# A change to a kernel

A Trainium2 kernel in raw Bass for eight cores. Each change is traced through the code before it is run; then its result is given, and at the end why.

## The inputs

From the reference program:

~~~python
D_MODEL = 1024
BATCH = 8
SEQ = 2048
DEPTH = 2
GRID_W = 64
CTX_LEN = 256
ROPE_THETA = 10000.0
EPS = 1e-6
Q_BLOCK = 128
MLA_HEADS = 8
MLA_Q_RANK = 256
MLA_KV_RANK = 128
MLA_NOPE = 64
MLA_ROPE = 32
MLA_V = 64
MLA_QK = MLA_NOPE + MLA_ROPE
NA_HEADS = 8
NA_HEAD_DIM = 64
NA_ROWS_MAX = 8
NA_COLS = 16
NA_DIM = NA_HEADS * NA_HEAD_DIM
GQA_HEADS = 8
GQA_KV_HEADS = 2
GQA_HEAD_DIM = 64
GQA_WINDOW = 128
DIFF_HEADS = 4
DIFF_HEAD_DIM = 64
FFN_HIDDEN = -(-8 * D_MODEL // (3 * 256)) * 256
EVEN_IN = [MLA_Q_RANK, MLA_KV_RANK, MLA_ROPE, NA_DIM, NA_DIM, NA_DIM]
EVEN_MIX = MLA_HEADS * MLA_V + NA_DIM
ODD_IN = [GQA_HEADS * GQA_HEAD_DIM, GQA_KV_HEADS * GQA_HEAD_DIM, GQA_KV_HEADS * GQA_HEAD_DIM,
          DIFF_HEADS * 2 * DIFF_HEAD_DIM, DIFF_HEADS * 2 * DIFF_HEAD_DIM, DIFF_HEADS * 2 * DIFF_HEAD_DIM]
ODD_MIX = GQA_HEADS * GQA_HEAD_DIM + DIFF_HEADS * 2 * DIFF_HEAD_DIM
def setup_inputs(seed: int = 0) -> dict:
    key = jax.random.key(seed)
    keys = list(jax.random.split(key, 48))
    def nrm(shape, s):
        return jax.random.normal(keys.pop(), shape, jnp.float32) * s
    def gain(n):
        return 1.0 + nrm((n,), 0.02)
    d = D_MODEL
    inp = {}
    inp['x'] = nrm((BATCH, SEQ, d), 1.0)
    inp['c'] = nrm((BATCH, d), 1.0)
    inp['ctx'] = nrm((BATCH, CTX_LEN, d), 1.0)
    inp['c_ctx'] = nrm((d,), 1.0)
    inp['l0_ada_w'] = nrm((d, 6 * d), 0.5 * d ** -0.5)
    inp['l0_ada_b'] = nrm((6 * d,), 0.02)
    inp['l0_norm1_g'] = gain(d)
    inp['l0_norm2_g'] = gain(d)
    inp['l0_w_in'] = nrm((d, sum(EVEN_IN)), d ** -0.5)
    inp['l0_mla_qa_g'] = gain(MLA_Q_RANK)
    inp['l0_mla_w_uq'] = nrm((MLA_Q_RANK, MLA_HEADS * MLA_QK), MLA_Q_RANK ** -0.5)
    inp['l0_mla_kva_g'] = gain(MLA_KV_RANK)
    inp['l0_mla_w_ukv'] = nrm((MLA_KV_RANK, MLA_HEADS * (MLA_NOPE + MLA_V)), MLA_KV_RANK ** -0.5)
    inp['l0_mla_qn_g'] = gain(MLA_QK)
    inp['l0_mla_kn_g'] = gain(MLA_QK)
    inp['l0_na_qn_g'] = gain(NA_HEAD_DIM)
    inp['l0_na_kn_g'] = gain(NA_HEAD_DIM)
    inp['l0_na_rpb'] = nrm((NA_HEADS, 2 * NA_ROWS_MAX - 1, 2 * NA_COLS - 1), 0.1)
    inp['l0_w_out'] = nrm((EVEN_MIX, d), EVEN_MIX ** -0.5)
    inp['l0_ffn_w_gate'] = nrm((d, FFN_HIDDEN), d ** -0.5)
    inp['l0_ffn_w_up'] = nrm((d, FFN_HIDDEN), d ** -0.5)
    inp['l0_ffn_w_down'] = nrm((FFN_HIDDEN, d), FFN_HIDDEN ** -0.5)
    inp['l1_ada_w'] = nrm((d, 6 * d), 0.5 * d ** -0.5)
    inp['l1_ada_b'] = nrm((6 * d,), 0.02)
    inp['l1_norm1_g'] = gain(d)
    inp['l1_norm2_g'] = gain(d)
    inp['l1_w_in'] = nrm((d, sum(ODD_IN)), d ** -0.5)
    inp['l1_gqa_qn_g'] = gain(GQA_HEAD_DIM)
    inp['l1_gqa_kn_g'] = gain(GQA_HEAD_DIM)
    inp['l1_gqa_sink'] = nrm((GQA_HEADS,), 0.5)
    inp['l1_diff_qn_g'] = gain(DIFF_HEAD_DIM)
    inp['l1_diff_kn_g'] = gain(DIFF_HEAD_DIM)
    inp['l1_diff_lq1'] = nrm((DIFF_HEAD_DIM,), 0.1)
    inp['l1_diff_lk1'] = nrm((DIFF_HEAD_DIM,), 0.1)
    inp['l1_diff_lq2'] = nrm((DIFF_HEAD_DIM,), 0.1)
    inp['l1_diff_lk2'] = nrm((DIFF_HEAD_DIM,), 0.1)
    inp['l1_diff_subln_g'] = gain(2 * DIFF_HEAD_DIM)
    inp['l1_w_out'] = nrm((ODD_MIX, d), ODD_MIX ** -0.5)
    inp['l1_ffn_w_gate'] = nrm((d, FFN_HIDDEN), d ** -0.5)
    inp['l1_ffn_w_up'] = nrm((d, FFN_HIDDEN), d ** -0.5)
    inp['l1_ffn_w_down'] = nrm((FFN_HIDDEN, d), FFN_HIDDEN ** -0.5)
    return inp
~~~

## The kernel

This version passes the check below. Parts that the changes do not touch are left out, as marked.

~~~python
import numpy as np
import concourse.bass as bass
import concourse.mybir as mybir
from concourse.bass_utils import run_bass_kernel_spmd
from concourse.alu_op_type import AluOpType as ALU
from contextlib import ExitStack
F32 = mybir.dt.float32
BF16 = mybir.dt.bfloat16
AF = mybir.ActivationFunctionType
AX = mybir.AxisListType
D = 1024
T = 2304
S = 2048
FH = 2816
NF = FH // 128
# ... lines 16 to 19 left out
CH = [(0, 512), (512, 512), (1024, 512), (1536, 512), (2048, 256)]
# ... lines 21 to 26 left out
NPC = _n
# ... lines 28 to 62 left out
class Sig:
# ... lines 64 to 69 left out
    def up(self, key):
        assert key not in self.now, key
        self.n += self.step
        self.now[key] = self.n
        return self.step
    def __getitem__(self, key):
        return 1 if self.told is None else self.told[key]
# ... lines 77 to 82 stand in the diff
    return CH[c][1] // 128
def roped(st, it):
# ... lines 85 to 106 left out
            w = [[('gv', c, t)] if t < ntile(c) else [] for t in range(4)]
# ... lines 108 to 125 left out
PR = {st: proj_rings(st) for st in ('P0a', 'P0b', 'P1')}
# ... lines 127 to 133 left out
    N = CH[c][1]
# ... lines 135 to 159 left out
def attn_steps(st):
    kinds = {'A0a': ['mla'], 'A0b': ['na'], 'A1': ['gqa', 'dif']}[st]
    steps, late = [], {}
# ... lines 163 to 165 left out
    todo = {}
# ... lines 167 to 189 left out
    if kinds[-1] == 'dif':
        c = ORD[st][-1]
        steps += [('nop', i) for i in range(6)] + [('sln', c, 3)] + [('nop', i) for i in range(6, 10)]
# ... lines 193 to 202 stand in the diff
    out = []
    for s in AT[st][0]:
# ... lines 205 to 207 left out
GI = {st: {g: i for i, g in enumerate(groups(st))} for st in AT}
# ... lines 209 to 211 left out
def program(told):
    nc = bass.Bass("TRN2", target_bir_lowering=False)
    es = ExitStack()
    def din(name, shape):
        return nc.dram_tensor(name, list(shape), F32, kind="ExternalInput").ap()
# ... lines 217 to 219 left out
    cs_d = {'P0a': din("cs0", [128, 2, S]), 'P1': din("cs1", [128, 2, S])}
# ... lines 221 to 224 left out
    wo_d = {l: din(f"wo{l}", [D, D]) for l in (0, 1)}
# ... lines 226 to 230 left out
    X = {n: nc.dram_tensor(n, [8, 128, T], F32).ap() for n in ('x_mid0', 'x_l1', 'x_mid1')}
    X['xin'], X['y'] = xin, y_out
    HD = {n: nc.dram_tensor('h_' + n, [8, 128, T], BF16).ap() for n in ('n10', 'n20', 'n11', 'n21')}
# ... lines 234 to 246 left out
    pb = [ps[:, b * 512:(b + 1) * 512] for b in range(8)]
    pair = [ps[:, s * 1024:(s + 1) * 1024].rearrange("p (a n) -> p a n", a=2) for s in range(2)]
    def at(kb, free, dt=BF16):
        n = int(np.prod(free)) * (2 if dt == F32 else 1)
        o = int(kb * 512)
        assert o + n <= ARN, (kb, free)
        a = arena[:, o:o + n]
        if dt == F32:
            a = a.bitcast(F32)
        if len(free) == 2:
            a = a.rearrange("p (a b) -> p a b", a=free[0])
        elif len(free) == 3:
            a = a.rearrange("p (a b c) -> p a b c", a=free[0], b=free[1])
        return a
    def pc(name, i=0, w=1):
        return pcol[:, PC[name] + i:PC[name] + i + w]
    def mt(name, rows=slice(0, 128)):
# ... lines 264 to 271 stand in the diff
    ebE = eb[:, 8 * 576:].rearrange("p (h n) -> p h n", h=8)
    PM = {
        'P0a': dict(wi=at(99, (8, 512)), wuq=at(107, (2, 768)), wukv=at(110, (1024,)), x=at(112, (8, 512), F32), xsq=at(128, (8, 512)),
                    h=[at(136 + 8 * i, (8, 512)) for i in range(2)], sq=[at(152 + i, (512,)) for i in range(6)],
                    qb=[at(158 + i, (512,)) for i in range(2)], sqkr=[at(160 + i, (512,)) for i in range(2)],
                    cqn=[at(162 + 2 * i, (2, 512)) for i in range(2)], ckvn=[at(166 + i, (512,)) for i in range(2)],
                    kro=[at(168 + 2 * i, (512,), F32) for i in range(2)], A=[at(172 + 2 * i, (512,), F32) for i in range(2)],
                    B=[at(176 + 2 * i, (512,), F32) for i in range(2)], R=[at(180 + 2 * i, (512,), F32) for i in range(4)],
# ... lines 280 to 290 stand in the diff
                    aw=[at(129 + 8 * i, (8, 512)) for i in range(3)]),
# ... lines 292 to 313 stand in the diff
        return sigs[name]
# ... lines 315 to 321 left out
    FULL = [sig(f'full{b}') for b in range(8)]
    FREE_A = [sig(f'free_a{b}') for b in range(8)]
    FREE_D = [sig(f'free_d{b}') for b in range(8)]
    END = {n: sig('end_' + n) for n in ('pe', 'act', 'dve', 'pool', 'sp')}
    WGT = {n: sig('w_' + n, 16) for n in ('wi', 'wuq', 'wukv', 'wo', 'wg0', 'wg1', 'wg2', 'wg3', 'wu0', 'wu1', 'wu2', 'wu3', 'wd')}
    XT = sig('xt', 16)
    CS = [sig(f'cs{i}', 16) for i in range(2)]
    HL = [sig(f'hl{i}', 16) for i in range(2)]
    HST = [sig(f'hst{i}', 16) for i in range(2)]
    XST = sig('xst', 16)
# ... lines 332 to 334 left out
    XSQ = sig('xsq')
# ... lines 336 to 338 left out
    NX = sig('nx')
# ... lines 340 to 343 left out
    PVD = sig('pvd')
# ... lines 345 to 351 left out
    HB = sig('hb')
    def freed(b, key):
# ... lines 354 to 364 stand in the diff
        i = ORD[st].index(c)
        return ORD[st][i - n] if i >= n else None
# ... lines 367 to 378 left out
        B = pv_bank(st, g)
# ... lines 380 to 383 left out
    def res_dn(st, c, d):
        b = 4 + d % 4
        return FREE_D[b].h, FREE_D[b][st, 'dn', c, d]
# ... lines 387 to 391 left out
        t0, N = CH[it[1]]
# ... lines 393 to 403 left out
    SLOT, PTS, PTP = {}, {}, {}
    for st_ in AT:
        n = 0
        att = []
# ... lines 408 to 417 left out
    def has_mask(s):
# ... lines 419 to 424 stand in the diff
        s = 1 if c == 4 else 0
        o = 0 if n == 1 else 24
        return (lambda b: modA[l, n][:, b, s:s + 1]), (lambda b: mod[l][:, o + b, s:s + 1]), MODS[l, n]
    def pe(e):
        held = {}
        def fill(banks, key):
            seen = []
            for b in banks:
                if b in held and held[b] not in seen:
                    seen.append(held[b])
                    e.wait_ge(*freed(*held[b]))
                held[b] = (banks[0], key)
        def project(st, it):
# ... lines 438 to 446 left out
            if kind in ('cq', 'ckv', 'kr'):
                col = {'cq': 128 * it[2], 'ckv': 256, 'kr': 384}[kind]
# ... lines 449 to 455 stand in the diff
                e.wait_ge(*fin_of(st, ('cq', c, 0)))
# ... lines 457 to 459 left out
            elif kind == 'kn':
                e.wait_ge(WGT['wukv'].h, WGT['wukv'][st])
                e.wait_ge(*fin_of(st, ('ckv', c, 0)))
                ins = e.matmul(pb[b][:, 0:N], m['wukv'][:, it[2] * 128:(it[2] + 1) * 128], m['ckvn'][sl][:, 0:N], start=True, stop=True)
            elif kind == 'v' and st == 'P0a':
                e.wait_ge(WGT['wukv'].h, WGT['wukv'][st])
                e.wait_ge(*fin_of(st, ('ckv', c, 0)))
                ins = e.matmul(pb[b], m['ckvn'][sl][:, it[2] * 128:(it[2] + 1) * 128], m['wukv'][:, 512:1024], start=True, stop=True)
            else:
                e.wait_ge(WGT['wi'].h, WGT['wi'][st])
                e.wait_ge(HL[sl].h, HL[sl][st, c])
# ... lines 471 to 480 stand in the diff
            kind, c = it[0], it[1]
            N = CH[c][1]
# ... lines 483 to 577 left out
        def values(st, s):
# ... lines 579 to 595 left out
            for j in range(2):
# ... lines 597 to 602 left out
                ins = e.matmul(pb[B + j][:, lo:hi], lhs, P[:, j, 0:hi - lo], start=(i == 0), stop=last)
            if kind == 'dif':
# ... lines 605 to 618 stand in the diff
                if st == 'P0a':
# ... lines 620 to 624 left out
                for i in range(len(seq) + 2):
                    if i < len(seq):
# ... lines 627 to 632 stand in the diff
                    scores(st, steps[k])
                    if k >= 3:
                        values(st, steps[k - 3])
            else:
                l = int(st[1])
                m = FM[l]
                for ci, c in enumerate(ORD[st]):
# ... lines 640 to 643 left out
                    for f in range(NF):
                        gi = min(f // 6, 3)
                        fo = (f - FG[gi][0]) * 128
                        for w, b in (('wg', f % 2 * 2), ('wu', f % 2 * 2 + 1)):
                            fill((b,), (st, c, f))
                            e.wait_ge(WGT[f'{w}{gi}'].h, WGT[f'{w}{gi}'][st])
# ... lines 650 to 657 stand in the diff
                        fill((b,), (st, 'dn', c, d))
# ... lines 659 to 669 stand in the diff
            kind, c = it[0], it[1]
# ... lines 671 to 778 left out
        def subln(st, c, h):
# ... lines 780 to 784 left out
            e.wait_ge(FULL[b].h, FULL[b][key])
# ... lines 786 to 795 stand in the diff
            e.activation(R[:, 0:N], R[:, 0:N], AF.Exp, scale=-0.5).then_inc(RS.h, RS.up((st, 'res', c)))
        e.wait_ge(CONST.h, CONST['pcol'])
        e.activation(cTb[:], pc('cv', 0, 16), AF.Silu).then_inc(CT.h, CT.up('c'))
        e.activation(es_sink[:], pc('sink', 0, 4), AF.Exp).then_inc(LAMA.h, LAMA.up('sink'))
        e.wait_ge(LAMD.h, LAMD['dot'])
        e.activation(lamt[:, 2:4], lamt[:, 0:2], AF.Exp).then_inc(LAMA.h, LAMA.up('lam'))
        for ph, st in enumerate(PHASES):
            begin(e, 'act', ph)
            if st[0] == 'P':
                seq = PR[st]['seq']
                for i in range(len(seq) + 2):
                    if i < len(seq):
# ... lines 808 to 813 stand in the diff
                        e.activation(eb[:, j * 1472:(j + 1) * 1472], PM[st]['tab'][j % 2], AF.Exp).then_inc(TABE.h, TABE.up(j))
            elif st[0] == 'A':
# ... lines 816 to 818 left out
                for k in range(len(steps)):
# ... lines 820 to 822 left out
                    for what in late.get(k - 5, []):
                        if what[1] == 'dif':
                            g = what[1:]
                            e.wait_ge(DIF.h, DIF[(st,) + g, 'o'])
                            if g[1] or g[2]:
                                pk = (st, 'sln', g[1], g[2] - 1) if g[2] else (st, 'sln', g[1] - 1, 3)
                                b = 2 * SLOT[pk]
                                e.wait_ge(FULL[b].h, FULL[b][pk])
                            e.activation(m['sqo'], m['dn'][:, 0, :], AF.Square).then_inc(SQO.h, SQO.up((st,) + g))
                    if k >= 1 and steps[k - 1][0] == 'sln':
                        subln(st, *steps[k - 1][1:])
# ... lines 834 to 840 stand in the diff
                        if j == 0 and before(st, c, 1) is not None:
                            p = before(st, c, 1)
                            e.wait_ge(HST[slot_of(st, p)].h, HST[slot_of(st, p)][st, p])
                        e.wait_ge(*res_op(st, c, j))
                        e.activation(m['h2'][:, 2 * j:2 * j + 2, 0:N], m['x'][:, 2 * j:2 * j + 2, 0:N], AF.Square).then_inc(XSQ.h, XSQ.up((st, c, j)))
            else:
                l = int(st[1])
                m = FM[l]
                for ci, c in enumerate(ORD[st]):
                    N = CH[c][1]
                    p = before(st, c, 1)
                    for f in range(NF):
# ... lines 853 to 855 left out
                        elif p is not None:
# ... lines 857 to 874 stand in the diff
            kind, c = it[0], it[1]
# ... lines 876 to 889 left out
            else:
                i, pv = r['A'][it]
                out, g = m['A'][i], 'qnr' if kind == 'qr' else HDOUT[it[2]][1]
                if pv and kind == 'qr':
                    e.wait_ge(PF.h, PF[st, 'qn', pv[1], 2 * pv[2] + 1])
                elif pv:
                    e.wait_ge(*fin_of(st, pv))
            if ro:
                e.wait_ge(QB.h, QB[q])
                e.wait_ge(CS[sl].h, CS[sl][st, c])
                ins = stt(out[:, 0:N], pb[b][:, 0:N], pc(g), m['cs'][sl][:, 0, 0:N], ALU.mult, ALU.mult)
            else:
                e.wait_ge(SQ.h, SQ[q])
                ins = e.tensor_scalar(out[:, 0:N], pb[b][:, 0:N], pc(g), None, ALU.mult)
            ins.then_inc(FREE_D[b].h, FREE_D[b].up(q))
        def rope_sin(st, it):
# ... lines 906 to 911 left out
            i, pv = PR[st]['B'][it]
            if pv:
                e.wait_ge(PC_.h, PC_[(st,) + pv])
            e.wait_ge(FULL[7].h, FULL[7][q, 'rot'])
            e.tensor_tensor(m['B'][i][:, 0:N], pb[7][:, 0:N], m['cs'][slot_of(st, c)][:, 1, 0:N], ALU.mult).then_inc(FREE_D[7].h, FREE_D[7].up((q, 'rot')))
        def finish(st, it):
            kind, c = it[0], it[1]
            r = PR[st]
            if it not in r['ss']:
                return
            t0, N = CH[c]
# ... lines 923 to 957 left out
                e.tensor_tensor(hd_out(it), m['A'][r['A'][it][0]][:, 0:N], R[:, 0:N], ALU.mult).then_inc(FIN.h, FIN.up(q))
# ... lines 959 to 1044 left out
            return stt(x[:, d, 0:N], pb[b][:, 0:N], mod[l][:, (16 if n == 1 else 40) + d, (1 if c == 4 else 0):(2 if c == 4 else 1)], x[:, d, 0:N], ALU.mult, ALU.add)
        def stream_norm(st, c, blocks, m):
# ... lines 1047 to 1057 stand in the diff
        for j in range(2):
            ins = e.tensor_tensor(lw[:, j * 64:(j + 1) * 64], pc('lam', 128 * j, 64), pc('lam', 128 * j + 64, 64), ALU.mult)
        ins.then_inc(LAMD.h, LAMD.up('prod'))
        e.wait_ge(LAMD.h, LAMD['prod'])
        e.tensor_reduce(lamt[:, 0:2], lw[:, 0:128].rearrange("p (a b) -> p a b", a=2), AX.X, ALU.add).then_inc(LAMD.h, LAMD.up('dot'))
# ... lines 1063 to 1067 left out
        for ph, st in enumerate(PHASES):
            begin(e, 'dve', ph)
            if st[0] == 'P':
# ... lines 1071 to 1074 left out
                for i in range(len(seq) + 3):
                    if i < len(seq):
                        rope_cos(st, seq[i])
                    if 2 <= i < len(seq) + 2:
# ... lines 1079 to 1084 stand in the diff
                l = 0 if st == 'A0b' else 1
                e.wait_ge(LAMD.h, LAMD['lam'])
# ... lines 1087 to 1107 left out
            else:
                l = int(st[1])
                m = FM[l]
                for ci, c in enumerate(ORD[st]):
                    N = CH[c][1]
                    p = before(st, c, 1)
                    for f in range(NF):
                        b = f % 2 * 2 + 1
                        if f == 0 and p is not None:
# ... lines 1117 to 1133 stand in the diff
            if mine:
# ... lines 1135 to 1149 left out
            e.tensor_tensor(a[:, 0:N], a[:, 0:N], m['B'][PR[st]['B'][it][0]][:, 0:N], ALU.add).then_inc(PC_.h, PC_.up(q))
# ... lines 1151 to 1187 left out
        def stream_shift(st, c, blocks, m, h):
            N = CH[c][1]
            _, Bc, ready = mods(st, c)
            for b in blocks:
                e.wait_ge(NX.h, NX[st, c, b])
# ... lines 1193 to 1199 stand in the diff
                e.dma_start(out=aw[:, k, :], in_=src[:, k, :]).then_inc(AW[i].h, AW[i].up((l, s) if k == 7 else (l, s, k)))
        def ffn_weights(l, names, wd):
            wgs = {'wg': wg_d, 'wu': wu_d}
            for w, gi in names:
                f0, n = FG[gi]
                weights(FM[l][w][gi], wgs[w][l].rearrange("(k p) n -> p k n", p=128)[:, :, f0 * 128:(f0 + n) * 128], f'{w}{gi}', f'F{l}', 8)
            if wd:
                weights(FM[l]['wd'], wd_d[l].rearrange("(f p) n -> p f n", p=128), 'wd', f'F{l}', NF)
        e.dma_start(out=mats[:], in_=mats_d).then_inc(MATS.h, MATS.up('mats'))
        for ph, st in enumerate(PHASES):
            begin(e, 'pool', ph)
            win = {l: win_d[l].rearrange("(k p) n -> p k n", p=128) for l in (0, 1)}
            if st == 'P0a':
                for s in range(4):
                    ada(0, s, aw0[s], s)
                weights(PM[st]['wi'], win[0][:, :, 0:512], 'wi', st, 8)
# ... lines 1216 to 1222 stand in the diff
                seq = PR[st]['seq']
                for i in range(len(seq) + 3):
                    if 2 <= i < len(seq) + 2:
# ... lines 1226 to 1231 stand in the diff
                    if n >= 3:
                        key = (st, 'ada') + slabs[n - 3]
                        e.wait_ge(FULL[2 * SLOT[key]].h, FULL[2 * SLOT[key]][key])
# ... lines 1235 to 1238 left out
            elif st[0] == 'A':
# ... lines 1240 to 1245 stand in the diff
                    if s[0] == 'nss':
                        c = s[1]
                        p = before(st, c, 1)
# ... lines 1249 to 1265 stand in the diff
            return src.rearrange("k p t -> p k t")[:, b0:b1, t0:t0 + N]
        def load_x(st, c, x, src):
            e.dma_start(out=x[:, :, 0:CH[c][1]], in_=chunk(src, c)).then_inc(XT.h, XT.up((st, c)))
        def load_h(st, c, h, src):
            sl = slot_of(st, c)
            e.dma_start(out=h[sl][:, :, 0:CH[c][1]], in_=chunk(src, c)).then_inc(HL[sl].h, HL[sl].up((st, c)))
        def store_h(st, c, h, dst):
            sl = slot_of(st, c)
            e.dma_start(out=chunk(dst, c), in_=h[:, :, 0:CH[c][1]]).then_inc(HST[sl].h, HST[sl].up((st, c)))
        def load_cs(st, c):
            if c == 4:
                return
            t0, N = CH[c]
            sl = slot_of(st, c)
            c2 = before(st, c)
            if c2 is not None and c2 < 4:
                lr = [it for it in PR[st]['seq'] if it[1] == c2 and roped(st, it)][-1]
                e.wait_ge(FREE_D[7].h, FREE_D[7][(st,) + lr, 'rot'])
            e.dma_start(out=PM[st]['cs'][sl][:, :, 0:N], in_=cs_d[st][:, :, t0:t0 + N]).then_inc(CS[sl].h, CS[sl].up((st, c)))
        e.dma_start(out=pcol[:], in_=pcol_d).then_inc(CONST.h, CONST.up('pcol'))
        for ph, st in enumerate(PHASES):
            begin(e, 'sp', ph)
            o = ORD[st]
# ... lines 1289 to 1301 left out
            elif st[0] == 'P':
# ... lines 1303 to 1305 left out
                for k, c in enumerate(o):
# ... lines 1307 to 1313 left out
                    if c2 is not None:
# ... lines 1315 to 1322 stand in the diff
                src, dst, hd = (xin, X['x_mid0'], HD['n20']) if st == 'A0b' else (X['x_l1'], X['x_mid1'], HD['n21'])
                for c in o:
                    p = before(st, c, 1)
                    if p is not None:
# ... lines 1327 to 1370 stand in the diff
            block.scalar(act)
# ... lines 1372 to 1385 left out
    pc = np.zeros((128, NPC), np.float32)
# ... lines 1387 to 1441 left out
~~~

## The check

Each version is built for the chip and then run in the instruction-level simulator with its race detector on. The run must end, and the outputs must be finite and agree with the reference within bounds. A version can fail by a data race, a semaphore race, a deadlock, NaN or inf, wrong values, a read of memory that it has not written, or a refusal by the build. The simulator fills memory that was never written with NaN and refuses most reads of bytes that still belong to an earlier tile. The race detector takes semaphore waits and drains, with what follows from them, as order. Queue order serves between TensorE's matmuls and transposes, except in the row-tile case below; on another engine it does not order a compute instruction's write after an earlier compute instruction's read, whatever the distance. It also counts as data races, when nothing orders them, two engines on one PSUM bank and 32-partition quadrant, reads included; two matmuls from different row tiles of one tiling mode into one bank and quadrant; and two Pool instructions in which different Q7 cores both read or both write the same 16 partitions, the cores being counted from each operand's start partition. A wait on an engine's compute instruction covers its earlier compute instructions. Most reads of SBUF or PSUM bytes last written under another tensor's name are refused, padding included.

## Change 1, to the kernel above

~~~diff
--- before.py
+++ after.py
@@ -77,6 +77,7 @@
 def ring(items, n, base=0):
     return {it: (base + i % n, items[i - n] if i >= n else None) for i, it in enumerate(items)}
 PHASES = ['P0a', 'A0a', 'P0b', 'A0b', 'F0', 'P1', 'A1', 'F1']
+FLOW = ('F0', 'P1', 'F1')
 ORD = {'P0a': [4, 0, 1, 2, 3], 'P0b': [4, 0, 1, 2, 3], 'P1': [4, 0, 1, 2, 3], 'A0a': [4, 0, 1, 2, 3], 'A0b': [4, 0, 1, 2, 3],
        'F0': [0, 4, 1, 2, 3], 'A1': [0, 1, 2, 3], 'F1': [0, 1, 2, 3]}
 def ntile(c):
@@ -193,10 +194,9 @@
     else:
         steps += [('nop', i) for i in range(5)]
     for k in sorted(todo):
-        if todo[k][0][0] == 'nss':
-            steps += [('nop', 20 + i) for i in range(4)]
-        steps += todo[k]
-    steps += [('nop', 30 + i) for i in range(8)]
+        if todo[k][0][0] == 'op':
+            steps += todo[k]
+    steps += [('nop', 30 + i) for i in range(4)]
     return steps, late
 AT = {st: attn_steps(st) for st in ('A0a', 'A0b', 'A1')}
 def groups(st):
@@ -264,8 +264,8 @@
         return mats[rows, MT[name]:MT[name] + 128]
     q0, k0, vv = at(0, (8, S + 256)), at(36, (8, T)), at(72, (18, 4, 192))
     nk, nq, nv = at(0, (4, T)), at(18, (4, T)), at(36, (18, 4, 192))
-    gq, gk, gv = at(36, (4, S)), at(52, (T,)), at(57, (18, 192))
-    dq, dk, dv = at(64, (4, S)), at(80, (4, T)), at(98, (18, 512))
+    gq, gk, gv = at(13.5, (4, S)), at(45.5, (T,)), at(125, (18, 192))
+    dq, dk, dv = at(29.5, (4, S)), at(99, (4, T)), at(171.5, (18, 512))
     mixA = at(99, (4, T))
     eb = at(125, (8 * 1472,))
     ebI = eb[:, 0:8 * 576].rearrange("p (h n) -> p h n", h=8)
@@ -280,11 +280,13 @@
                     cs=[at(188 + 4 * i, (2, 512), F32) for i in range(2)]),
         'P0b': dict(wi=at(153, (8, 1536)), h=[at(63 + 8 * i, (8, 512)) for i in range(2)], sq=[at(79 + i, (512,)) for i in range(6)],
                     R=[at(85 + 2 * i, (512,), F32) for i in range(4)], tab=[at(93, (1472,), F32), at(117, (1472,), F32)]),
-        'P1': dict(wi=at(0, (8, 2304)), h=[at(116 + 8 * i, (8, 512)) for i in range(2)], sq=[at(132 + i, (512,)) for i in range(6)],
-                   qb=[at(138 + i, (512,)) for i in range(2)], R=[at(140 + 2 * i, (512,), F32) for i in range(4)],
-                   A=[at(148 + 2 * i, (512,), F32) for i in range(5)], B=[at(158 + 2 * i, (512,), F32) for i in range(2)],
-                   cs=[at(178 + 4 * i, (2, 512), F32) for i in range(2)]),
+        'P1': dict(wi=[at(149 + 4.5 * k, (2304,)) for k in range(5)] + [at(4.5 * k, (2304,)) for k in range(3)],
+                   h=[at(56 + 8 * i, (8, 512)) for i in range(2)], sq=[at(50 + i, (512,)) for i in range(6)],
+                   qb=[at(146 + i, (512,)) for i in range(2)], R=[at(72 + 2 * i, (512,), F32) for i in range(4)],
+                   A=[at(132 + 2 * i, (512,), F32) for i in range(5)], B=[at(142 + 2 * i, (512,), F32) for i in range(2)],
+                   cs=[at(199, (2, 512), F32), at(83, (2, 512), F32)]),
     }
+    PM['P0a']['wi'], PM['P0b']['wi'] = ([PM[n]['wi'][:, k, :] for k in range(8)] for n in ('P0a', 'P0b'))
     aw0 = [at(36 + 8 * i, (8, 512)) for i in range(4)]
     AM = {
         'A0a': dict(PT=[at(a, (2, 512)) for a in (117, 119, 121, 123, 193, 195)], rc=[at(125 + 2 * i, (512,), F32) for i in range(2)],
@@ -292,22 +294,26 @@
         'A0b': dict(PT=[at(a, (2, 512)) for a in (63, 65, 67, 69, 173, 175)], mixB=[at(71 + 4 * i, (4, 512)) for i in range(2)],
                     rc=[at(79 + 2 * i, (512,), F32) for i in range(2)], x=at(83, (8, 512), F32), h2=at(117, (8, 512)),
                     tmp=[at(193 + 2 * i, (512,), F32) for i in range(2)], R=at(197, (512,), F32), wo=at(177, (8, 1024))),
-        'A1': dict(PT=[at(a, (2, 512)) for a in (116, 118, 120, 122, 194, 196)], mixB=[at(124 + 4 * i, (4, 512)) for i in range(2)],
-                   rc=[at(132 + 2 * i, (512,), F32) for i in range(2)], dl=at(136, (2, 512), F32), dn=at(140, (2, 512), F32),
-                   sqo=at(144, (512,)), Rs=at(145, (512,), F32), x=at(178, (8, 512), F32), h2=at(147, (8, 512)),
-                   tmp=[at(155 + 2 * i, (512,), F32) for i in range(2)], R=at(159, (512,), F32), wo=at(162, (8, 1024))),
+        'A1': dict(PT=[at(a, (2, 512)) for a in (117, 119, 121, 123, 198, 200)], mixB=[at(4 * i, (4, 512)) for i in range(2)],
+                   rc=[at(8 + 2 * i, (512,), F32) for i in range(2)], dl=at(190, (2, 512), F32), dn=at(194, (2, 512), F32),
+                   sqo=at(170, (512,)), Rs=at(168, (512,), F32), x=at(50, (8, 512), F32), h2=at(66, (8, 512)),
+                   tmp=[at(74 + 2 * i, (512,), F32) for i in range(2)], R=at(78, (512,), F32), wo=at(80, (8, 1024))),
     }
     def ffn_w(kg, ku):
         return [at(a, (8, n * 128)) for a, (_, n) in zip(kg, FG)], [at(a, (8, n * 128)) for a, (_, n) in zip(ku, FG)]
+    def parts(free, *pieces):
+        kb = free / 512
+        return [at(a + kb * i, (free,)) for a, n in pieces for i in range(n)]
     FM = {
-        0: dict(wd=at(64, (NF, 1024)), act=at(108, (NF, 512)), h=[at(130 + 8 * i, (8, 512)) for i in range(2)],
-                sg=[at(146 + i, (512,)) for i in range(2)], x=at(173, (8, 512), F32), hn=at(189, (8, 512)), R=at(197, (512,), F32),
-                tmp=[at(199 + 2 * i, (512,), F32) for i in range(2)]),
-        1: dict(wd=at(88, (NF, 1024)), act=at(132, (NF, 512)), h=[at(154 + 8 * i, (8, 512)) for i in range(2)],
-                sg=[at(170 + i, (512,)) for i in range(2)], x=at(173, (8, 512), F32)),
+        0: dict(wd=parts(1024, (99, 9), (177, 8), (79, 2), (199, 2), (173, 1)), act=parts(512, (133, 15), (72, 7)),
+                h=[at(56 + 8 * i, (8, 512)) for i in range(2)], sg=[at(175 + i, (512,)) for i in range(2)],
+                x=AM['A0b']['x'], hn=AM['A0b']['h2'], R=AM['A0b']['R'], tmp=AM['A0b']['tmp']),
+        1: dict(wd=parts(1024, (0, 6), (14, 7), (80, 9)), act=parts(512, (192, 11), (127, 5), (168, 3), (28, 1), (98, 1), (12, 1)),
+                h=[at(119, (8, 512)), at(184, (8, 512))], sg=[at(171, (512,)), at(29, (512,))],
+                x=AM['A1']['x'], hn=AM['A1']['h2'], R=AM['A1']['R'], tmp=AM['A1']['tmp']),
     }
-    FM[0]['wg'], FM[0]['wu'] = ffn_w((149, 0, 24, 48), (161, 12, 36, 56))
-    FM[1]['wg'], FM[1]['wu'] = ffn_w((0, 24, 48, 72), (12, 36, 60, 80))
+    FM[0]['wg'], FM[0]['wu'] = ffn_w((149, 0, 24, 48), (161, 12, 36, 125))
+    FM[1]['wg'], FM[1]['wu'] = ffn_w((132, 156, 30, 111), (144, 99, 172, 42))
     sigs = {}
     def sig(name, step=1):
         sigs[name] = Sig(nc, told, name, step)
@@ -354,11 +360,14 @@
         f = FREE_D[b] if told and key in FREE_D[b].told else FREE_A[b]
         return f.h, f[key]
     def begin(e, me, ph):
-        if ph == 0:
+        if ph == 0 or PHASES[ph] in FLOW:
             return
         for n in END:
             if n != me:
                 e.wait_ge(END[n].h, END[n][ph - 1])
+    def end(e, me, ph):
+        if ph + 1 == len(PHASES) or PHASES[ph + 1] not in FLOW:
+            e.drain().then_inc(END[me].h, END[me].up(ph))
     def slot_of(st, c):
         return ORD[st].index(c) % 2
     def before(st, c, n=2):
@@ -419,6 +428,13 @@
         return s[0] == 'att' and s[1] in ('na', 'gqa') and len(units(s[1], s[2])[s[4]][3]) > 0
     def prev_c(st, c, n=1):
         return before(st, c, n)
+    def prior(st, c):
+        p = before(st, c, 1)
+        if p is not None:
+            return st, p
+        if st in ('F0', 'F1'):
+            return ('A0b', ORD['A0b'][-1]) if st == 'F0' else ('A1', ORD['A1'][-1])
+        return None
     NX_OF = {'A0b': ('n20', 0, 2), 'A1': ('n21', 1, 2), 'F0': ('n11', 1, 1), 'P0a': ('n10', 0, 1)}
     def mods(st, c):
         _, l, n = NX_OF[st]
@@ -449,7 +465,7 @@
                 e.wait_ge(WGT['wi'].h, WGT['wi'][st])
                 e.wait_ge(H.h, H[st, c])
                 for k in range(8):
-                    ins = e.matmul(pb[b][:, 0:N], m['wi'][:, k, col:col + 128], m['h'][sl][:, k, 0:N], start=(k == 0), stop=(k == 7))
+                    ins = e.matmul(pb[b][:, 0:N], m['wi'][k][:, col:col + 128], m['h'][sl][:, k, 0:N], start=(k == 0), stop=(k == 7))
             elif kind in ('qr', 'qn'):
                 col = 512 + it[2] * 128 if kind == 'qr' else it[2] * 128
                 e.wait_ge(WGT['wuq'].h, WGT['wuq'][st])
@@ -471,10 +487,10 @@
                 for k in range(8):
                     if kind == 'hd':
                         col = HDOUT[it[2]][2] + it[3] * 128
-                        ins = e.matmul(pb[b][:, 0:N], m['wi'][:, k, col:col + 128], m['h'][sl][:, k, 0:N], start=(k == 0), stop=(k == 7))
+                        ins = e.matmul(pb[b][:, 0:N], m['wi'][k][:, col:col + 128], m['h'][sl][:, k, 0:N], start=(k == 0), stop=(k == 7))
                     else:
                         col, w = VCOL[st, kind]
-                        ins = e.matmul(pb[b][:, 0:w], m['h'][sl][:, k, it[2] * 128:(it[2] + 1) * 128], m['wi'][:, k, col:col + w],
+                        ins = e.matmul(pb[b][:, 0:w], m['h'][sl][:, k, it[2] * 128:(it[2] + 1) * 128], m['wi'][k][:, col:col + w],
                                        start=(k == 0), stop=(k == 7))
             ins.then_inc(FULL[b].h, FULL[b].up(q))
         def sums(st, it):
@@ -605,14 +621,13 @@
                 for j in range(2):
                     ins = e.matmul(pb[6 + j][:, lo:hi], mt('one'), P[:, j, 0:hi - lo], start=(i == 0), stop=last)
             ins.then_inc(PVD.h, PVD.up(key))
-        def norm_sum(l, c):
+        def norm_sum(st, c, b, h):
             N = CH[c][1]
-            st = f'F{l}'
-            fill((4,), (st, 'nss', c))
-            e.wait_ge(XSQ.h, XSQ[st, c, 7])
+            fill((b,), (st, 'nss', c))
+            e.wait_ge(XSQ.h, XSQ[st, c, 7 if st[0] == 'F' else 3])
             for k in range(8):
-                ins = e.matmul(pb[4][:, 0:N], mt('one'), FM[l]['hn'][:, k, 0:N], start=(k == 0), stop=(k == 7))
-            ins.then_inc(FULL[4].h, FULL[4].up((st, 'nss', c)))
+                ins = e.matmul(pb[b][:, 0:N], mt('one'), h[:, k, 0:N], start=(k == 0), stop=(k == 7))
+            ins.then_inc(FULL[b].h, FULL[b].up((st, 'nss', c)))
         for ph, st in enumerate(PHASES):
             begin(e, 'pe', ph)
             if st[0] == 'P':
@@ -627,6 +642,8 @@
                         project(st, seq[i])
                     if i >= 2:
                         sums(st, seq[i - 2])
+                    if st == 'P1' and i == 4:
+                        norm_sum('F0', ORD['F0'][-1], 7, FM[0]['hn'])
             elif st[0] == 'A':
                 steps = AT[st][0]
                 for k in range(len(steps)):
@@ -650,8 +667,8 @@
                             for k in range(8):
                                 ins = e.matmul(pb[b][:, 0:N], m[w][gi][:, k, fo:fo + 128], h[:, k, 0:N], start=(k == 0), stop=(k == 7))
                             ins.then_inc(FULL[b].h, FULL[b].up((st, c, f)))
-                        if f == 4 and ci and l == 0:
-                            norm_sum(l, ORD[st][ci - 1])
+                        if f == 4 and (ci == 0 or l == 0):
+                            norm_sum(*prior(st, c), 4, m['hn'])
                     e.wait_ge(WGT['wd'].h, WGT['wd'][st])
                     for d in range(8):
                         b = 4 + d % 4
@@ -659,11 +676,9 @@
                         for f in range(NF):
                             if d == 0:
                                 e.wait_ge(*hidden(st, c, f))
-                            ins = e.matmul(pb[b][:, 0:N], m['wd'][:, f, d * 128:(d + 1) * 128], m['act'][:, f, 0:N], start=(f == 0), stop=(f == NF - 1))
+                            ins = e.matmul(pb[b][:, 0:N], m['wd'][f][:, d * 128:(d + 1) * 128], m['act'][f][:, 0:N], start=(f == 0), stop=(f == NF - 1))
                         ins.then_inc(FULL[b].h, FULL[b].up((st, 'dn', c, d)))
-                if l == 0:
-                    norm_sum(l, ORD[st][-1])
-            e.drain().then_inc(END['pe'].h, END['pe'].up(ph))
+            end(e, 'pe', ph)
     SSN = {'nrm': D, 'cq': 256, 'ckv': 128, 'qn': 96, 'kn': 96, 'hd': 64}
     def act(e):
         def squares(st, it):
@@ -786,10 +801,11 @@
             e.activation(m['Rs'], pb[b], AF.Ln, bias=EPS, scale=1.0 / 128).then_inc(FREE_A[b].h, FREE_A[b].up(key))
             e.wait_ge(FREE_A[b].h, FREE_A[b][key])
             e.activation(m['Rs'], m['Rs'], AF.Exp, scale=-0.5).then_inc(RS.h, RS.up(key))
-        def stream_root(st, c, b, key, R, prev):
+        def stream_root(st, c, b, key, R):
             N = CH[c][1]
-            if prev is not None:
-                e.wait_ge(NX.h, NX[st, prev, 7])
+            pv = prior(st, c)
+            if pv:
+                e.wait_ge(NX.h, NX[pv + (7,)])
             e.wait_ge(FULL[b].h, FULL[b][key])
             e.activation(R[:, 0:N], pb[b][:, 0:N], AF.Ln, bias=EPS, scale=1.0 / D).then_inc(FREE_A[b].h, FREE_A[b].up(key))
             e.wait_ge(FREE_A[b].h, FREE_A[b][key])
@@ -808,6 +824,9 @@
                         squares(st, seq[i])
                     if i >= 2:
                         roots(st, seq[i - 2])
+                    if st == 'P1' and i == 6:
+                        c = ORD['F0'][-1]
+                        stream_root('F0', c, 7, ('F0', 'nss', c), FM[0]['R'])
                     if st == 'P0b' and i % 5 == 4 and i // 5 < 8:
                         j = i // 5
                         e.wait_ge(TAB[j % 2].h, TAB[j % 2][j])
@@ -834,7 +853,7 @@
                     if k >= 1 and steps[k - 1][0] == 'nss':
                         c = steps[k - 1][1]
                         key = (st, 'nss', c)
-                        stream_root(st, c, 2 * SLOT[key], key, m['R'], before(st, c, 1))
+                        stream_root(st, c, 2 * SLOT[key], key, m['R'])
                     if k >= 2 and steps[k - 2][0] == 'op':
                         _, c, j = steps[k - 2]
                         N = CH[c][1]
@@ -857,18 +876,16 @@
                             e.wait_ge(*hidden(st, p, NF - 2 + f))
                         e.wait_ge(FULL[b].h, FULL[b][st, c, f])
                         e.activation(m['sg'][f % 2][:, 0:N], pb[b][:, 0:N], AF.Silu).then_inc(FREE_A[b].h, FREE_A[b].up((st, c, f)))
-                        if f == 5 and p is not None and l == 0:
-                            stream_root(st, p, 4, (st, 'nss', p), m['R'], before(st, p, 1))
+                        if f == 5 and (ci == 0 or l == 0):
+                            ps_, pc_ = prior(st, c)
+                            stream_root(ps_, pc_, 4, (ps_, 'nss', pc_), m['R'])
                     if l == 0:
-                        if p is not None:
-                            e.wait_ge(HST[slot_of(st, p)].h, HST[slot_of(st, p)][st, p])
+                        ps_, pc_ = prior(st, c)
+                        e.wait_ge(HST[slot_of(ps_, pc_)].h, HST[slot_of(ps_, pc_)][ps_, pc_])
                         for d in range(8):
                             e.wait_ge(*res_dn(st, c, d))
                             e.activation(m['hn'][:, d, 0:N], m['x'][:, d, 0:N], AF.Square).then_inc(XSQ.h, XSQ.up((st, c, d)))
-                if l == 0:
-                    c = ORD[st][-1]
-                    stream_root(st, c, 4, (st, 'nss', c), m['R'], before(st, c, 1))
-            e.drain().then_inc(END['act'].h, END['act'].up(ph))
+            end(e, 'act', ph)
     def dve(e):
         stt = e.scalar_tensor_tensor
         def rope_cos(st, it):
@@ -1047,11 +1064,12 @@
             N = CH[c][1]
             A, _, ready = mods(st, c)
             e.wait_ge(RS.h, RS[st, 'res', c])
+            pv = prior(st, c)
             for b in blocks:
-                n = ORD[st].index(c) * 8 + b
-                if n >= 2:
-                    pk = (st, c, b - 2) if b >= 2 else (st, before(st, c, 1), 6 + b)
-                    e.wait_ge(HB.h, HB[pk])
+                if b >= 2:
+                    e.wait_ge(HB.h, HB[st, c, b - 2])
+                elif pv:
+                    e.wait_ge(HB.h, HB[pv + (6 + b,)])
                 stt(m['tmp'][b % 2][:, 0:N], m['x'][:, b, 0:N], A(b), m['R'][:, 0:N], ALU.mult, ALU.mult).then_inc(NX.h, NX.up((st, c, b)))
         e.wait_ge(CONST.h, CONST['pcol'])
         lw = at(198, (128,), F32)
@@ -1079,6 +1097,8 @@
                         rope_sin(st, seq[i - 2])
                     if i >= 3:
                         finish(st, seq[i - 3])
+                    if st == 'P1' and 7 <= i < 11:
+                        stream_norm('F0', ORD['F0'][-1], (2 * i - 14, 2 * i - 13), FM[0])
             elif st[0] == 'A':
                 steps, late = AT[st]
                 m = AM[st]
@@ -1117,17 +1137,15 @@
                             e.wait_ge(FULL[7].h, FULL[7][st, 'dn', p, 7])
                         e.wait_ge(FREE_A[b - 1].h, FREE_A[b - 1][st, c, f])
                         e.wait_ge(FULL[b].h, FULL[b][st, c, f])
-                        e.tensor_tensor(m['act'][:, f, 0:N], pb[b][:, 0:N], m['sg'][f % 2][:, 0:N], ALU.mult).then_inc(FREE_D[b].h, FREE_D[b].up((st, c, f)))
-                        if f >= 7 and f < 11 and p is not None and l == 0:
-                            stream_norm(st, p, (2 * f - 14, 2 * f - 13), m)
+                        e.tensor_tensor(m['act'][f][:, 0:N], pb[b][:, 0:N], m['sg'][f % 2][:, 0:N], ALU.mult).then_inc(FREE_D[b].h, FREE_D[b].up((st, c, f)))
+                        if f >= 7 and f < 11 and (ci == 0 or l == 0):
+                            stream_norm(*prior(st, c), (2 * f - 14, 2 * f - 13), m)
                     for d in range(8):
                         b = 4 + d % 4
                         e.wait_ge(XT.h, XT[st, c])
                         e.wait_ge(FULL[b].h, FULL[b][st, 'dn', c, d])
                         residual(st, l, 2, c, d, b, m['x']).then_inc(FREE_D[b].h, FREE_D[b].up((st, 'dn', c, d)))
-                if l == 0:
-                    stream_norm(st, ORD[st][-1], range(8), m)
-            e.drain().then_inc(END['dve'].h, END['dve'].up(ph))
+            end(e, 'dve', ph)
     def pool(e):
         mine = []
         def alone():
@@ -1193,7 +1211,7 @@
                 e.tensor_scalar(h[:, b, 0:N], m['tmp'][b % 2][:, 0:N], Bc(b), None, ALU.add).then_inc(HB.h, HB.up((st, c, b)))
         def weights(dst, src, w, st, n):
             for k in range(n):
-                e.dma_start(out=dst[:, k, :], in_=src[:, k, :]).then_inc(WGT[w].h, WGT[w].up(st if k == n - 1 else (st, k)))
+                e.dma_start(out=dst[k] if type(dst) is list else dst[:, k, :], in_=src[:, k, :]).then_inc(WGT[w].h, WGT[w].up(st if k == n - 1 else (st, k)))
         def ada(l, s, aw, i):
             src = ada_d[l].rearrange("(k p) n -> p k n", p=128)[:, :, s * 512:(s + 1) * 512]
             for k in range(8):
@@ -1216,7 +1234,7 @@
                 weights(PM[st]['wuq'], wuq_d.rearrange("(k p) n -> p k n", p=128), 'wuq', st, 2)
                 e.dma_start(out=PM[st]['wukv'], in_=wukv_d).then_inc(WGT['wukv'].h, WGT['wukv'].up(st))
             if st == 'P1':
-                weights(AM['A1']['wo'], wo_d[1].rearrange("(k p) n -> p k n", p=128), 'wo', 'A1', 8)
+                e.wait_ge(FULL[3].h, FULL[3]['F0', ORD['F0'][-1], NF - 1])
             if st[0] == 'P':
                 ones = {'P0a': vv, 'P0b': nv, 'P1': gv}[st]
                 e.memset(ones[:, :, 64:128] if st == 'P1' else ones[:, :, :, 64:128], 1.0).then_inc(VFILL.h, VFILL.up(st))
@@ -1226,6 +1244,8 @@
                         rope_sum(st, seq[i - 2])
                     if i >= 3:
                         finish(st, seq[i - 3])
+                    if st == 'P1' and 7 <= i < 11:
+                        stream_shift('F0', ORD['F0'][-1], (2 * i - 14, 2 * i - 13), FM[0], FM[0]['hn'])
             elif st == 'A0a':
                 slabs = [(0, s) for s in range(4, 12)] + [(1, s) for s in range(12)]
                 for n, (l, s) in enumerate(slabs):
@@ -1240,6 +1260,7 @@
                 if st == 'A0b':
                     ffn_weights(0, [('wg', 0), ('wu', 0)], False)
                 else:
+                    weights(AM['A1']['wo'], wo_d[1].rearrange("(k p) n -> p k n", p=128), 'wo', 'A1', 8)
                     ffn_weights(1, [('wg', 0), ('wu', 0), ('wg', 1)], False)
                 steps = AT[st][0]
                 for s in steps:
@@ -1249,17 +1270,21 @@
                         stream_shift(st, c, range(8), AM[st], AM[st]['h2'])
             else:
                 l = int(st[1])
+                sa, c = prior(st, ORD[st][0])
+                lst = (sa,) + [x for x in AT[sa][0] if x[0] == 'att'][-1]
+                e.wait_ge(PVD.h, PVD[lst])
+                ffn_weights(l, [('wg', 1), ('wu', 1), ('wg', 2), ('wu', 2), ('wg', 3), ('wu', 3)][l:], False)
+                key = (sa, 'op', c, 3)
+                e.wait_ge(FULL[2 * SLOT[key]].h, FULL[2 * SLOT[key]][key])
+                ffn_weights(l, [], True)
+                stream_shift(sa, c, range(8), FM[l], FM[l]['hn'])
                 if l == 0:
-                    ffn_weights(0, [('wg', 1), ('wu', 1), ('wg', 2), ('wu', 2), ('wg', 3), ('wu', 3)], True)
                     for c in ORD[st][:-1]:
                         stream_shift(st, c, range(8), FM[0], FM[0]['hn'])
                     c = ORD[st][-1]
-                    e.wait_ge(FULL[3].h, FULL[3][st, c, 17])
+                    e.wait_ge(FULL[3].h, FULL[3][st, c, 11])
                     weights(PM['P1']['wi'], win[1], 'wi', 'P1', 8)
-                    stream_shift(st, c, range(8), FM[0], FM[0]['hn'])
-                else:
-                    ffn_weights(1, [('wu', 1), ('wg', 2), ('wu', 2), ('wg', 3), ('wu', 3)], True)
-            e.drain().then_inc(END['pool'].h, END['pool'].up(ph))
+            end(e, 'pool', ph)
     def sp(e):
         def chunk(src, c, b0=0, b1=8):
             t0, N = CH[c]
@@ -1315,8 +1340,21 @@
                         li = [it for it in PR[st]['seq'] if it[1] == c2][-1]
                         b = PR[st]['q'][li][0]
                         e.wait_ge(FULL[b].h, FULL[b][(st,) + li])
+                    if st == 'P1':
+                        if k < 2:
+                            e.wait_ge(FULL[3].h, FULL[3]['F0', o[-1 - k], NF - 1])
+                        e.wait_ge(HST[slot_of('F0', c)].h, HST[slot_of('F0', c)]['F0', c])
                     load_h(st, c, m['h'], HD['n10' if st == 'P0b' else 'n11'])
                     if st == 'P1':
+                        if k == 1:
+                            p = ORD['F0'][-1]
+                            for d in range(8):
+                                e.wait_ge(*res_dn('F0', p, d))
+                                e.dma_start(out=chunk(X['x_l1'], p, d, d + 1), in_=FM[0]['x'][:, d:d + 1, 0:CH[p][1]]).then_inc(XST.h, XST.up(('F0', p, d)))
+                            e.wait_ge(HB.h, HB['F0', p, 7])
+                            store_h('F0', p, FM[0]['hn'], HD['n11'])
+                            e.wait_ge(XST.h, XST['F0', p, 7])
+                            e.wait_ge(NX.h, NX['F0', p, 7])
                         load_cs(st, c)
             elif st in ('A0b', 'A1'):
                 m = AM[st]
@@ -1327,44 +1365,50 @@
                         e.wait_ge(NX.h, NX[st, p, 7])
                         e.wait_ge(XST.h, XST[st, p, 3])
                     load_x(st, c, m['x'], src)
+                    nx = PHASES[ph + 1]
+                    if c == o[-1]:
+                        lst = (st,) + [x for x in AT[st][0] if x[0] == 'att'][-1]
+                        e.wait_ge(PVD.h, PVD[lst])
+                        e.wait_ge(HST[slot_of(st, ORD[nx][0])].h, HST[slot_of(st, ORD[nx][0])][st, ORD[nx][0]])
+                        load_h(nx, ORD[nx][0], FM[int(nx[1])]['h'], hd)
                     for j in range(4):
                         e.wait_ge(*res_op(st, c, j))
                         e.dma_start(out=chunk(dst, c, 2 * j, 2 * j + 2), in_=m['x'][:, 2 * j:2 * j + 2, 0:CH[c][1]]).then_inc(XST.h, XST.up((st, c, j)))
+                    if c == o[-1]:
+                        e.wait_ge(HST[slot_of(st, ORD[nx][1])].h, HST[slot_of(st, ORD[nx][1])][st, ORD[nx][1]])
+                        load_h(nx, ORD[nx][1], FM[int(nx[1])]['h'], hd)
                     e.wait_ge(HB.h, HB[st, c, 7])
                     store_h(st, c, m['h2'], hd)
-                e.wait_ge(XST.h, XST[st, o[-1], 3])
-                for c in o[-2:]:
-                    e.wait_ge(HST[slot_of(st, c)].h, HST[slot_of(st, c)][st, c])
             elif st[0] == 'F':
                 l = int(st[1])
                 m = FM[l]
                 src, dst = (X['x_mid0'], X['x_l1']) if l == 0 else (X['x_mid1'], y_out)
                 hd = HD['n20' if l == 0 else 'n21']
-                load_h(st, o[0], m['h'], hd)
+                sa = ('A0b', 'A1')
                 for k, c in enumerate(o):
                     p = before(st, c, 1)
-                    if k + 1 < len(o):
-                        if p is not None:
-                            e.wait_ge(FULL[3].h, FULL[3][st, p, NF - 1])
+                    ps_, pc_ = prior(st, c)
+                    if k + 1 < len(o) and k >= 1:
+                        e.wait_ge(FULL[3].h, FULL[3][st, p, NF - 1])
+                        hs = HST[slot_of(sa[l], o[k + 1])]
+                        e.wait_ge(hs.h, hs[sa[l], o[k + 1]])
                         load_h(st, o[k + 1], m['h'], hd)
                     if p is not None and l == 0:
                         e.wait_ge(HB.h, HB[st, p, 7])
                         store_h(st, p, m['hn'], HD['n11'])
-                    if p is not None:
-                        if l == 0:
-                            e.wait_ge(NX.h, NX[st, p, 7])
-                        e.wait_ge(XST.h, XST[st, p, 7])
+                    if k == 0 or l == 0:
+                        e.wait_ge(NX.h, NX[ps_, pc_, 7])
+                    e.wait_ge(XST.h, XST[ps_, pc_, 7 if p is not None else 3])
                     load_x(st, c, m['x'], src)
                     for d in range(8):
+                        if l == 0 and k == len(o) - 1:
+                            break
                         e.wait_ge(*res_dn(st, c, d))
                         e.dma_start(out=chunk(dst, c, d, d + 1), in_=m['x'][:, d:d + 1, 0:CH[c][1]]).then_inc(XST.h, XST.up((st, c, d)))
-                e.wait_ge(XST.h, XST[st, o[-1], 7])
-                if l == 0:
-                    e.wait_ge(HB.h, HB[st, o[-1], 7])
-                    store_h(st, o[-1], m['hn'], HD['n11'])
-                    for c in o[-2:]:
-                        e.wait_ge(HST[slot_of(st, c)].h, HST[slot_of(st, c)][st, c])
-            e.nop().then_inc(END['sp'].h, END['sp'].up(ph))
+                if l == 1:
+                    e.wait_ge(XST.h, XST[st, o[-1], 7])
+            if ph + 1 == len(PHASES) or PHASES[ph + 1] not in FLOW:
+                e.nop().then_inc(END['sp'].h, END['sp'].up(ph))
     with es:
         with nc.Block() as block:
             block.tensor(pe)
~~~

### Trace

1. The diff, in order.
- `FLOW` names F0, P1 and F1, whose opening barriers go.
- `attn_steps` keeps only the trailing 'op' steps and drops the trailing 'nss'.
- The arena moves gq, gk, gv, dq, dk, dv and the P1, A1 and FM buffers. `wi`, `wd` and `act` become lists.
- `begin`/`end`: END semaphores only before phases outside FLOW and after the last phase.
- `prior` names the preceding chunk across phases. `norm_sum`, `stream_root`, `stream_norm` and `stream_shift` run for the previous phase's last chunk inside F0, P1 and F1 (bank 4, and bank 7 in P1).
- Pool: later weight loads behind PVD, 'op' and FULL waits.
- SP: first h loads of F move into A; the F0 tail moves into P1 at `k == 1`, before `load_cs`.

2. Barriers. A1 is not in FLOW, so `end` after P1 drains and ups END, and `begin` of A1 waits on `END[n][ph - 1]`, that key. Before F0, P1 and F1 neither is emitted. The keys match.

3. F0 layout in KB: wg0 149-161, wu0 161-173, wg1 0-12, wu1 12-24, wg2 24-36, wu2 36-48, wg3 48-56, wu3 125-133, h 56-72, act 72-79 and 133-148, wd 79-83, 99-117, 173-175, 177-193 and 199-203, sg 175-177, x 83-99, hn 117-125, tmp 193-197, R 197-199. These are disjoint and end at 203, the end of the old `tmp`.
Do early loads hit live A0b data? wg1 to wu3 cover nk, nq, nv and eb, and wait for PVD of the last 'att'; the masks and scores precede that product. wd covers mixA (99-117), wo (177-193) and rc (79-83), and waits for FULL of the last op, j=3, which needed the mix. Closed by `e.wait_ge(FULL[2 * SLOT[key]].h, ...)`.

4. SP's h loads for F0: chunk 0 to 56-64 over nv and PT after PVD; chunk 4 to 64-72 over PT and the first KB of mixB after the four `res_op` waits. The DRAM reads wait on HST of the A0b chunk. Can another increment meet that HST wait? h2 is single, and ACT waits for the previous chunk's HST before its squares, so stores never overlap. It closes.

5. A1 to F1: wg2 30-42, wu2 172-184, wg3 111-119, wu3 42-50 and wu1 99-111 lie over dq, dv, dk, PT and gk, after PVD. wd 0-12, 14-28 and 80-98 lie over mixB, rc, gq and wo, after the last op. h[1] at 184-192 reaches dl (190-194), and loads after the residuals. act at 192-203 is first written by DVE after FULL of an F1 matmul, which the PE issued after all attention. x at 50-66 reloads after NX 7 and XST 3. Closed.

6. PSUM: `norm_sum(*prior(st, c), 4, ...)` uses `fill((4,), ...)`. Could DVE still read PV results in bank 4? The sum waits for XSQ of the last chunk, which follows `res_op`, the op, and the mix that those PV reads produced. Freeing is by `FREE_A[b].up(key)` under the same key. No conflict appears. In P1 bank 7 is filled by the held mechanism; the rotation's own lines are left out.

7. P1 over F0 memory: `wi` 149-171.5 and 0-13.5 cover wg0, wu0, wg1 and the start of wu1; the pool waits for FULL[3] at f=11, the last tile of groups 0 and 1. The gv memset at 125 waits for f=21. A, B, qb, R, sq, dk and dv are written after FULL of P1 projections, which follow all matmuls of PE's F0 phase; the PSUM page of the Trainium skill says that matmuls complete in program order. Closed.

8. cs[1] at 83-87 lies on F0's x. P1 chunk 0 has index 1, so slot 1. At `k == 1` SP first waits `HB['F0', 3, 7]`, stores hn, waits for XST 7 and `NX['F0', 3, 7]`, then `load_cs(st, 0)`. The overwrite is ordered. Does anything upstream of those waits need this very load?

9. Producers: DVE gives F0's blocks at `7 <= i < 11`: blocks 0,1 at i=7, 2,3 at i=8, 4,5 at i=9, 6,7 at i=10. The call stands after `rope_cos(st, seq[i])` in the same iteration. So NX block 7 follows `rope_cos` of seq[0] to seq[10] on DVE. `rope_cos` has, for a roped item, `e.wait_ge(CS[sl].h, CS[sl][st, c])`. The Pool's block 7 follows NX.

10. How many seq items come from chunk 4, first in ORD['P1'] and without a table (`if c == 4: return`)? gq and dq are (4, S), with no context columns, so chunk 4 needs no queries. Keys: gk is one block of 128 and dk is four. Values: `('gv', c, t)` for t < ntile(4) = 256 // 128 = 2, and dv (512 wide) likewise two. That is 1+4+2+2 = 9 items, seq[0] to seq[8]. The order within chunks (lines 85-125) is left out, but seq[9] and seq[10] then belong to chunk 0.

11. The trip at i=9: if seq[9] is a roped head of chunk 0, DVE waits for CS[1] of chunk 0 before blocks 4 to 7. SP issues that load only after NX 7 and HB 7. NX 7 comes from DVE at i=10. DVE waits for SP, SP for DVE, and the Pool waits on NX. If seq[9] is a value tile and seq[10] a head, i=10 closes the same cycle before blocks 6,7. Only two non-roped items at the start of chunk 0 would escape it. Every head of chunk 0 is a candidate (gq 4, gk 1, dq 4, dk 4 against 8 value tiles).

12. Other order checks: PE's nss at i=4 needs XSQ 7, from ACT's F0 tail, ahead of P1; ACT's root at i=6 needs the PE's sum. Neither waits on CS. HB two blocks back comes from the Pool one iteration earlier; that chain runs.

13. Weighing: the layouts and the F0 and F1 crossings close. The risk is the chunk-0 table load placed behind F0's tail, while DVE needs that table at i=9 or 10 before it can finish the tail. With nine context items this is a cycle on every schedule, unless the unseen order puts two value tiles first. The forecast is a deadlock, with a pass left open by the unseen order.

Verdict before the run: it deadlocks (chance of passing: 41 in 100).

### Result

The version deadlocked.

~~~text
DeadlockException: Deadlock detected!
simulate(): machine quiescent with 5 timeline(s) still parked — deadlock:
  Core 0: SP waits for PL, PL waits for DVE, DVE waits for SP.
  Core 0: SP is stuck at I-26711 (EventSemaphore, just before kernel.py:1299): hb (Sem181) is 76 and must be >= 80. PL I-26081 (TensorScalarPtr, kernel.py:1211) would add 1, but comes 1 instruction after I-26080, where PL is stuck; 35 more instructions would add to it.
  Core 0: PL is stuck at I-26080 (EventSemaphore, just before kernel.py:1211): nx (Sem168) is 116 and must be >= 117. DVE I-23701 (TensorScalarPtr, kernel.py:1073) would add 1, but comes 6 instructions after I-23695, where DVE is stuck; 35 more instructions would add to it.
  Core 0: DVE is stuck at I-23695 (EventSemaphore, just before kernel.py:917): cs1 (Sem154) is 32 and must be >= 48. SP I-26715 (DMACopy, kernel.py:1309) would add 16, but comes 4 instructions after I-26711, where SP is stuck; 1 more instruction would add to it.
  Core 0: PE is stuck at I-9181 (EventSemaphore, just before kernel.py:493): free_d1 (Sem127) is 80 and must be >= 81. DVE I-23698 (TensorScalarPtr, kernel.py:978) would add 1, but comes 3 instructions after I-23695, where DVE is stuck; 53 more instructions would add to it.
  Core 0: ACT is stuck at I-19599 (EventSemaphore, just before kernel.py:712): full1 (Sem111) is 88 and must be >= 89. PE I-9191 (Matmult, kernel.py:493) would add 1, but comes 10 instructions after I-9181, where PE is stuck; 60 more instructions would add to it.
~~~

## Trying a fix

Steps 8 to 11 found it. SP lacks `hb` 80 (block 7), Pool lacks `nx` 117 (block 4), and DVE lacks `cs1` 48, chunk 0's table, at i=9. The repair must issue that table before the `HB` wait, off F0's `x`: swapping the `cs` slots puts it on spent `wd` at 199.

~~~diff
--- before.py
+++ after.py
@@ -285,5 +285,5 @@
                    qb=[at(146 + i, (512,)) for i in range(2)], R=[at(72 + 2 * i, (512,), F32) for i in range(4)],
                    A=[at(132 + 2 * i, (512,), F32) for i in range(5)], B=[at(142 + 2 * i, (512,), F32) for i in range(2)],
-                   cs=[at(199, (2, 512), F32), at(83, (2, 512), F32)]),
+                   cs=[at(83, (2, 512), F32), at(199, (2, 512), F32)]),
     }
     PM['P0a']['wi'], PM['P0b']['wi'] = ([PM[n]['wi'][:, k, :] for k in range(8)] for n in ('P0a', 'P0b'))
@@ -1352,9 +1352,10 @@
                                 e.wait_ge(*res_dn('F0', p, d))
                                 e.dma_start(out=chunk(X['x_l1'], p, d, d + 1), in_=FM[0]['x'][:, d:d + 1, 0:CH[p][1]]).then_inc(XST.h, XST.up(('F0', p, d)))
+                        load_cs(st, c)
+                        if k == 1:
                             e.wait_ge(HB.h, HB['F0', p, 7])
                             store_h('F0', p, FM[0]['hn'], HD['n11'])
                             e.wait_ge(XST.h, XST['F0', p, 7])
                             e.wait_ge(NX.h, NX['F0', p, 7])
-                        load_cs(st, c)
             elif st in ('A0b', 'A1'):
                 m = AM[st]
~~~

Chunk 0's table now waits only for F0's last residuals, which follow every matmul that reads `wd` at 199-203. Chunk 1's table takes 83-87 at k=2, after `XST` 7 and `NX` 7, so F0's `x` is finished. No space is added and the semaphore counts stay. The cycle is gone; what remains is a fault that the deadlock hid, in late P1, A1 or F1, whose left-out lines cannot be checked. Chance of passing: 72 in 100.

The patched version passed the check.

The run confirms that the ring is gone and that no hidden fault fails the check; the patched version was not run on a chip. It cures the fault and gives up no overlap. "must" is too strong: DVE and Pool could instead handle all eight blocks before DVE's `rope_cos` of seq[9], four at i=7 and four at i=8; this is untried. "waits only" is inexact: SP first passes `e.wait_ge(HST[slot_of('F0', c)].h, ...)` and the `FULL[3]` waits for F0's chunk 3 (k=0) and chunk 2 (k=1), among others.

## Why change 1 failed

The rule, from code and message: an in-order queue stuck at a wait issues nothing later, so a load behind a wait cannot serve an engine that needs the load before it can do its part in satisfying that wait. The change put the load there because `cs` slot 1 lay on F0's `x`, which the norm still reads. Before the change, barriers finished F0's tail before P1. The waits are the program's own and form a cycle on every schedule, so a chip would hang too (not run).

The trace in hindsight. Steps 8, 9 and 11 decided it, and they hold: the load behind NX and HB 7, the norm behind `rope_cos`, and the trip at i=9. Step 10's nine context items rested on left-out lines; the result shows that DVE met a roped item of chunk 0 before blocks 4 to 7, so the escape left open in steps 11 and 13, two value tiles first, does not occur. The message names no second fault, the trace named none, and the patched version passed.

To carry over. When a tail of one phase is interleaved into the next phase's loop, check each engine's queue order: a load, or any other work, placed behind a wait for the tail must not be something that an engine producing the tail needs, directly or through other engines, before the tail in its own queue.
